# A change to a kernel

A Trainium2 kernel in Tile for eight cores. Each change is traced through the code before it is run; then its result is given, and at the end why.

## The reference

~~~python
import jax, jax.numpy as jnp
from jax import lax
import numpy as np
D_MODEL = 1024
BATCH = 1
SEQ = 1024
DEPTH = 1
CHUNK = 64
D_RNN = 1280
N_LRU_BLOCKS = 16
LRU_BLOCK = D_RNN // N_LRU_BLOCKS
CONV_WIDTH = 4
LRU_C = 8.0
N_HEADS = 16
N_KV_HEADS = 4
HEAD_DIM = 64
Q_GROUP = N_HEADS // N_KV_HEADS
WINDOW = 128
WINDOW_CHUNKS = WINDOW // CHUNK
D_ATTN = N_HEADS * HEAD_DIM
D_KV = N_KV_HEADS * HEAD_DIM
D_FF = ((-(-8 * D_MODEL // 3)) + 255) // 256 * 256
RMS_EPS = 1e-6
IN_SPLITS = [D_RNN, D_RNN, D_ATTN, D_KV, D_KV, D_MODEL, D_MODEL]
D_IN = sum(IN_SPLITS)
kernel_name = "hybrid_rglru_swa_sink_alibi_sandwich"
def rms_norm(x, g):
    xf = x.astype(jnp.float32)
    y = xf * lax.rsqrt(jnp.mean(xf * xf, axis=-1, keepdims=True) + RMS_EPS)
    return (y * g.astype(jnp.float32)).astype(x.dtype)
def _lru_combine(left, right):
    a_l, b_l = left
    a_r, b_r = right
    return a_l * a_r, a_r * b_l + b_r
def rg_lru_branch(u, conv_w, conv_b, w_rg, b_rg, w_ig, b_ig, lru_lambda):
    B, S, _ = u.shape
    u = lax.conv_general_dilated(
        u, conv_w[:, None, :].astype(u.dtype), window_strides=(1,),
        padding=[(CONV_WIDTH - 1, 0)], dimension_numbers=("NWC", "WIO", "NWC"),
        feature_group_count=D_RNN) + conv_b
    ub = u.reshape(B, S, N_LRU_BLOCKS, LRU_BLOCK)
    r = jax.nn.sigmoid(jnp.einsum("bsnc,ncd->bsnd", ub, w_rg).reshape(B, S, D_RNN) + b_rg)
    i = jax.nn.sigmoid(jnp.einsum("bsnc,ncd->bsnd", ub, w_ig).reshape(B, S, D_RNN) + b_ig)
    log_a = -LRU_C * r.astype(jnp.float32) * jax.nn.softplus(-lru_lambda.astype(jnp.float32))
    a = jnp.exp(log_a)
    b = jnp.sqrt(-jnp.expm1(2.0 * log_a)) * (i * u).astype(jnp.float32)
    _, h = lax.associative_scan(_lru_combine, (a, b), axis=1)
    return h.astype(u.dtype)
def _shift_chunks(t, s):
    if s == 0:
        return t
    pad = [(0, 0), (s, 0)] + [(0, 0)] * (t.ndim - 2)
    return jnp.pad(t, pad)[:, : t.shape[1]]
def sliding_window_sink_attention(q, k, v, attn_sinks):
    B, S, _ = q.shape
    NC = S // CHUNK
    KB = WINDOW_CHUNKS * CHUNK
    q = q.reshape(B, NC, CHUNK, N_KV_HEADS, Q_GROUP, HEAD_DIM)
    k = k.reshape(B, NC, CHUNK, N_KV_HEADS, HEAD_DIM)
    v = v.reshape(B, NC, CHUNK, N_KV_HEADS, HEAD_DIM)
    kb = jnp.concatenate([_shift_chunks(k, s) for s in reversed(range(WINDOW_CHUNKS))], axis=2)
    vb = jnp.concatenate([_shift_chunks(v, s) for s in reversed(range(WINDOW_CHUNKS))], axis=2)
    scale = HEAD_DIM ** -0.5
    scores = jnp.einsum("bcqkgd,bcskd->bckgqs", q, kb).astype(jnp.float32) * scale
    slopes = jnp.exp2(-8.0 * (jnp.arange(N_HEADS, dtype=jnp.float32) + 1.0) / N_HEADS)
    qi = jnp.arange(CHUNK)[:, None]
    kj = jnp.arange(KB)[None, :]
    dist = jnp.abs(qi + (WINDOW_CHUNKS - 1) * CHUNK - kj).astype(jnp.float32)
    alibi = (-slopes[:, None, None] * dist).reshape(N_KV_HEADS, Q_GROUP, CHUNK, KB)
    scores = scores + alibi
    src_chunk = jnp.arange(NC)[:, None] - (WINDOW_CHUNKS - 1) + kj // CHUNK
    valid = src_chunk >= 0
    scores = jnp.where(valid[None, :, None, None, None, :], scores, -jnp.inf)
    sink = jnp.broadcast_to(attn_sinks.astype(jnp.float32).reshape(1, 1, N_KV_HEADS, Q_GROUP, 1, 1),
                            scores.shape[:-1] + (1,))
    probs = jax.nn.softmax(jnp.concatenate([scores, sink], axis=-1), axis=-1)[..., :-1]
    out = jnp.einsum("bckgqs,bcskd->bcqkgd", probs.astype(v.dtype), vb)
    return out.reshape(B, S, D_ATTN)
def setup_float32(seed: int = 0) -> dict:
    key = jax.random.key(0)
    ks = jax.random.split(key, 24)
    f32 = jnp.float32
    L = DEPTH
    def nrm(k, shape, fan_in):
        return jax.random.normal(k, shape, f32) * (fan_in ** -0.5)
    def gain(k, shape):
        return 1.0 + 0.05 * jax.random.normal(k, shape, f32)
    u = jax.random.uniform(ks[9], (L, D_RNN), f32, 0.9, 0.999)
    a0 = u ** (1.0 / LRU_C)
    lru_lambda = jnp.log(a0) - jnp.log1p(-a0)
    return {
        "x": jax.random.normal(ks[0], (BATCH, SEQ, D_MODEL), f32),
        "norm_pre_mix": gain(ks[1], (L, D_MODEL)),
        "w_in": nrm(ks[2], (L, D_MODEL, D_IN), D_MODEL),
        "conv_w": nrm(ks[3], (L, CONV_WIDTH, D_RNN), CONV_WIDTH),
        "conv_b": 0.02 * jax.random.normal(ks[4], (L, D_RNN), f32),
        "w_rg": nrm(ks[5], (L, N_LRU_BLOCKS, LRU_BLOCK, LRU_BLOCK), LRU_BLOCK),
        "b_rg": 0.02 * jax.random.normal(ks[6], (L, D_RNN), f32),
        "w_ig": nrm(ks[7], (L, N_LRU_BLOCKS, LRU_BLOCK, LRU_BLOCK), LRU_BLOCK),
        "b_ig": 0.02 * jax.random.normal(ks[8], (L, D_RNN), f32),
        "lru_lambda": lru_lambda,
        "attn_sinks": 0.5 * jax.random.normal(ks[10], (L, N_HEADS), f32),
        "w_lru_br": nrm(ks[11], (L, D_RNN, D_MODEL), D_RNN),
        "w_attn_br": nrm(ks[12], (L, D_ATTN, D_MODEL), D_ATTN),
        "b_gate": 0.02 * jax.random.normal(ks[13], (L, 2 * D_MODEL), f32),
        "w_out": nrm(ks[14], (L, D_MODEL, D_MODEL), D_MODEL),
        "norm_post_mix": gain(ks[15], (L, D_MODEL)),
        "norm_pre_ffn": gain(ks[16], (L, D_MODEL)),
        "w_ffn_gate": nrm(ks[17], (L, D_MODEL, D_FF), D_MODEL),
        "w_ffn_up": nrm(ks[18], (L, D_MODEL, D_FF), D_MODEL),
        "w_ffn_down": nrm(ks[19], (L, D_FF, D_MODEL), D_FF),
        "norm_post_ffn": gain(ks[20], (L, D_MODEL)),
    }
def reference_float32(x, norm_pre_mix, w_in, conv_w, conv_b, w_rg, b_rg, w_ig, b_ig, lru_lambda,
              attn_sinks, w_lru_br, w_attn_br, b_gate, w_out, norm_post_mix,
              norm_pre_ffn, w_ffn_gate, w_ffn_up, w_ffn_down, norm_post_ffn):
    bounds = [0] + [int(c) for c in np.cumsum(IN_SPLITS)]
    for l in range(DEPTH):
        h = rms_norm(x, norm_pre_mix[l])
        proj = h @ w_in[l]
        lru_u, lru_y, q, k, v, g_lru_pre, g_attn_pre = [
            proj[..., bounds[j]:bounds[j + 1]] for j in range(len(IN_SPLITS))]
        g_lru = jax.nn.sigmoid(g_lru_pre + b_gate[l, :D_MODEL])
        g_attn = jax.nn.sigmoid(g_attn_pre + b_gate[l, D_MODEL:])
        lru_h = rg_lru_branch(lru_u, conv_w[l], conv_b[l], w_rg[l], b_rg[l],
                              w_ig[l], b_ig[l], lru_lambda[l])
        lru_out = lru_h * jax.nn.gelu(lru_y)
        attn_out = sliding_window_sink_attention(q, k, v, attn_sinks[l])
        merged = g_lru * (lru_out @ w_lru_br[l]) + g_attn * (attn_out @ w_attn_br[l])
        mix = merged @ w_out[l]
        x = x + rms_norm(mix, norm_post_mix[l])
        h = rms_norm(x, norm_pre_ffn[l])
        f = (jax.nn.silu(h @ w_ffn_gate[l]) * (h @ w_ffn_up[l])) @ w_ffn_down[l]
        x = x + rms_norm(f, norm_post_ffn[l])
    return x
_drawn_inputs = setup_float32
def setup_float32(seed=0):
    import zlib
    import numpy as np
    out = dict(_drawn_inputs(seed))
    spreads = {}
    factors = {'b_rg': 8.0, 'b_ig': 8.0, 'b_gate': 8.0}
    for name, (base, spread) in spreads.items():
        noise = np.random.default_rng([zlib.crc32(name.encode()), seed]).standard_normal(out[name].shape)
        drawn = base * np.exp(spread * noise) if base else spread * noise
        out[name] = __import__('jax').numpy.asarray(drawn.astype(out[name].dtype))
    for name, factor in factors.items():
        out[name] = (out[name] * factor).astype(out[name].dtype)
    return out
def setup_inputs():
    return {k: jnp.asarray(v).astype(jnp.bfloat16) for k, v in setup_float32(0).items()}
def reference(**inputs):
    out = reference_float32(**{k: v.astype(jnp.float32) for k, v in inputs.items()})
    return jax.tree.map(lambda v: v.astype(jnp.bfloat16), out)
~~~

## The kernel

This version passes the check below. Parts that the changes do not touch are left out, as marked.

~~~python
import numpy as np
import ml_dtypes
from concourse import mybir, bass
from concourse.libnrt import PhysicalAddress, logical_to_physical_core_id
from concourse.replica_groups import get_dma_mask_from_physical
F32 = mybir.dt.float32
BF = mybir.dt.bfloat16
ACT = mybir.ActivationFunctionType
ALU = mybir.AluOpType
AX = mybir.AxisListType
ALL = [list(range(8))]
CORES = ("core_a", "core_b", "hbm")
EPS = 1e-6
ENG = mybir.EngineType
def input_shard_spec():
    return {
        "x": (None, CORES, None),
        "conv_w": (None, None, CORES),
        "conv_b": (None, CORES),
        "b_rg": (None, CORES),
        "b_ig": (None, CORES),
        "lru_lambda": (None, CORES),
        "w_rg": (None, CORES, None, None),
        "w_ig": (None, CORES, None, None),
        "attn_sinks": (None, CORES),
    }
def kernel(tc, ins, outs):
    with tc.manual_schedule(engines={ENG.PE, ENG.Activation, ENG.DVE, ENG.SP, ENG.Pool}):
        body(tc, ins, outs)
def body(tc, ins, outs):
# ... lines 31 to 50 left out
    def sdma(dst, src, depth=4):
        i = nc.sync.dma_start(out=dst, in_=src)
        if len(stream) >= depth:
            tc.add_manual_dep(i.ins, stream[-depth].ins.name,
                              mybir.DependencyInfo(mybir.DependencyClass.Sync, mybir.DependencyReason.DATA), reason="pace")
        stream.append(i)
        return i
# ... lines 58 to 63 left out
    ):
        turn = {"big": 0, "sml": 0}
        def psbig(name):
            turn["big"] += 1
            return pp.tile([128, 1024], F32, name=name, offset=(turn["big"] - 1) % 3 * 4096)
        def bank(name, b, shape=(128, 512), dt=F32):
            return pp.tile(list(shape), dt, name=name, offset=b * 2048)
        def psml(name, shape=(128, 512), dt=F32):
            turn["sml"] += 1
            return bank(name, 6 + turn["sml"] % 2, shape, dt)
        wph = tc.sbuf_pool(name="ph1", bufs=1)
        p1 = wph.__enter__()
        def t1_(name, shape, dt, **kw):
            return p1.tile(list(shape), dt, name=name, **kw)
        win = {}
        WN = {"u0": 128, "mix": 128, "q": 128, "y0": 128, "v": 64, "g0": 128, "g1": 128}
# ... lines 80 to 86 left out
        uc0, uc1 = t1_("uc0", (128, 1024), BF), t1_("uc1", (128, 1024), BF)
        tr0 = t1_("tr0", (128, 1024), F32)
        tri1 = t1_("tri1", (64, 1024), F32)
# ... lines 90 to 93 left out
        ti0 = t1_("ti0", (128, 1024), BF)
        bb1 = t1_("bb1", (64, 1024), BF)
        a0 = t1_("a0", (128, 1024), F32)
        a1 = t1_("a1", (64, 1024), F32)
        y0, y1 = t1_("y0", (128, 1024), BF), t1_("y1", (64, 1024), BF)
        xo = cp.tile([128, 1024], BF, name="xo")
        nc.sync.dma_start(out=xo[:], in_=ins["x"][0, :, :])
        ident = cp.tile([128, 128], BF, name="ident")
        nc.scalar.dma_start(out=ident[:], in_=t_id[:, :])
        grow = cp.tile([8, 2, 128], BF, name="grow")
        nc.gpsimd.dma_start(out=grow[:, 0, :], in_=ins["norm_pre_mix"][0, :].rearrange("(k p) -> k p", p=128))
        nc.gpsimd.dma_start(out=grow[:, 1, :], in_=ins["norm_pre_ffn"][0, :].rearrange("(k p) -> k p", p=128))
        ones = cp.tile([128, 128], BF, name="ones")
        nc.gpsimd.memset(ones[:], 1.0)
        eps = cp.tile([128, 1], F32, name="eps")
        nc.vector.memset(eps[:], EPS)
        warm = cp.tile([128, 512], BF, name="warm")
# ... lines 111 to 115 left out
        dum = cp.tile([128, 1], F32, name="dum")
        def preload(func):
            nc.scalar.activation(dum[:], eps[:], func)
        preload(ACT.Sqrt)
        pid = nc.sync.partition_id()
        kvh = pid // 2
        for nm in ("v", "g0", "g1"):
            win[nm] = t1_("win_" + nm, (128, 8, WN[nm]), BF)
        def wld(nm, lo, n, start, eng=None):
            return (eng or nc.sync).dma_start(out=win[nm][:, :, lo:lo + n],
                                       in_=w_in[0, :, bass.ds(start, n)].rearrange("(k p) n -> p k n", p=128))
        wld("u0", 0, 128, pid * 160)
# ... lines 128 to 130 left out
        parf = cp.tile([128, 2, 8], F32, name="parf")
        nc.gpsimd.memset(parf[:], 0.0)
        prow = cp.tile([8, 160], BF, name="prow")
        nc.gpsimd.dma_start(out=prow[0:4, :], in_=ins["conv_w"][0, :, :])
        for j, nm in enumerate(["conv_b", "b_rg", "b_ig", "lru_lambda"]):
            nc.gpsimd.dma_start(out=prow[4 + j:5 + j, :], in_=ins[nm][0:1, :])
        sink = cp.tile([128, 1], BF, name="sink")
        def wgt_load(eng, g):
            w = ins[("w_rg", "w_ig")[g]]
            eng.dma_start(out=wgt[0:80, 2 * g, 0:80], in_=w[0, 0, :, :])
            eng.dma_start(out=wgt[80:128, 2 * g, 80:128], in_=w[0, 1, 0:48, 0:48])
            eng.dma_start(out=wgt[32:64, 2 * g + 1, 80:128], in_=w[0, 1, 48:80, 0:48])
            eng.dma_start(out=wgt[80:128, 4, 32 * g:32 * g + 32], in_=w[0, 1, 0:48, 48:80])
            eng.dma_start(out=wgt[32:64, 5, 32 * g:32 * g + 32], in_=w[0, 1, 48:80, 48:80])
        for j, nm in enumerate(("norm_post_mix", "norm_post_ffn")):
            nc.gpsimd.dma_start(out=gzt[0:1, j, :], in_=ins[nm][0:1, :])
        brow = cp.tile([2, 128], BF, name="brow")
        for j in range(2):
            nc.sync.dma_start(out=brow[j:j + 1, :], in_=ins["b_gate"][0:1, bass.ds(pid * 128 + j * 1024, 128)])
        nslope = cp.tile([128, 1], F32, name="nslope")
        nc.sync.dma_start(out=nslope[:], in_=t_slope[bass.ds(pid, 1), :].rearrange("a p -> p a"))
        erep = cp.tile([128, 128], BF, name="erep")
        nc.sync.dma_start(out=erep[:], in_=t_rep[bass.ds(pid, 1), :, :].rearrange("a p c -> (a p) c"))
        for h in range(2):
            nc.sync.dma_start(out=sink[h * 64:(h + 1) * 64, :], in_=ins["attn_sinks"][0:1, h:h + 1].broadcast_to([64, 1]))
        for g in range(2):
            wgt_load(nc.sync, g)
        dst = cp.tile([128, 2, 128], F32, name="dst")
        def rstd_of(ssq, name, bias=None, pool=cp):
            sd = pool.tile([128, 1], F32, name=name + "_sd")
            nc.scalar.activation(sd[:], ssq, ACT.Sqrt, scale=1.0 / 1024.0, bias=(bias if bias is not None else eps[:, 0:1]))
            r = pool.tile([128, 1], F32, name=name + "_r")
            nc.vector.reciprocal(r[:], sd[:])
            return r
        junk = cp.tile([128, 1024], BF, name="junk")
        ssq = cp.tile([128, 2], F32, name="ssq")
        bsq = cp.tile([128, 1], F32, name="bsq")
        nc.vector.scalar_tensor_tensor(junk[:, 512:], xo[:, 512:], 1.0, xo[:, 512:], ALU.mult, ALU.mult, accum_out=ssq[:, 0:1])
        nc.scalar.activation(junk[:, 0:512], xo[:, 0:512], ACT.Square, accum_out=ssq[:, 1:2])
        nc.vector.tensor_scalar(bsq[:], ssq[:, 0:1], 1.0 / 1024.0, EPS, ALU.mult, ALU.add)
        rs = rstd_of(ssq[:, 1:2], "n1", bias=bsq[:, 0:1])
        nc.scalar.dma_start(out=dst[:], in_=t_dist[:, :, :])
        wup = bank("wup", 4)
        for i in range(8):
            nc.tensor.matmul(wup[:], lhsT=warm[:, 0:128], rhs=warm[:], start=True, stop=True)
        gps = psml("gps", (128, 2, 8), BF)
        for j in range(2):
            nc.tensor.transpose(gps[:, j, :], grow[:, j, :], ident[0:8, 0:8])
        gcol = cp.tile([128, 2, 8], BF, name="gcol")
        nc.vector.tensor_copy(gcol[:], gps[:])
        gmix, gpre = gcol[:, 0, :], gcol[:, 1, :]
        gcf = cp.tile([128, 8], F32, name="gcf")
        nc.gpsimd.tensor_copy(gcf[:], gpre)
        NQ = 4
        KQ = 8 // NQ
        hT, xs = [], []
        xsf = t1_("xsf", (128, 8, 128), BF, tag="pT", bufs=2)[:].rearrange("p k t -> p (k t)")
        for a in range(NQ):
            x_ = xsf[:, a * KQ * 128:(a + 1) * KQ * 128]
            nc.vector.tensor_scalar(x_, xo[:, a * KQ * 128:(a + 1) * KQ * 128], rs[:, 0:1], None, ALU.mult)
            xs.append(x_)
        for a in range(NQ):
            pt = psml("pt%d" % a, (128, KQ, 128), BF)
            for k in range(KQ):
                nc.tensor.transpose(pt[:, k, :], xs[a][:, k * 128:(k + 1) * 128], ident[:])
            hlast = nc.vector.tensor_tensor(hown[a][:], pt[:], gmix[:, a * KQ:(a + 1) * KQ].unsqueeze(2).broadcast_to([128, KQ, 128]), ALU.mult)
            hT.append(p1.tile([128, 8, KQ, 128], BF, name="hT%d" % a))
        with tc.collective(replica_groups=ALL, shared_outs=[h[:] for h in hT], sems=NQ) as cc:
            s = cc.sems
            n = [cc.remote_dma_broadcast_einops(hT[a][:], hown[a][:], remote_sem=s[a], repeat="R P K F -> S P R K F")
                 for a in range(NQ)]
            for a in range(NQ):
                cc.wait_inc(s[a], n[a], acquire=[hT[a][:]])
        prp = psml("prp", (128, 2, 8), BF)
        nc.tensor.transpose(prp[:, 0, :], prow[:, 0:128], ident[0:8, 0:8])
        nc.tensor.transpose(prp[0:64, 1, :], prow[:, 96:160], ident[0:8, 0:8])
        nc.vector.tensor_copy(parf[:, 0, :], prp[:, 0, :])
        nc.vector.tensor_copy(parf[32:64, 1, :], prp[32:64, 1, :])
        bgp = psml("bgp", (128, 2), BF)
        nc.tensor.transpose(bgp[:], brow[:], ident[0:2, 0:2])
        bgf = cp.tile([128, 2], F32, name="bgf")
        nc.vector.tensor_copy(bgf[:], bgp[:])
        sc = cp.tile([128, 2, 8], F32, name="sc")
        c2 = cp.tile([128, 2, 4], F32, name="c2")
        lo = cp.tile([64, 4], F32, name="lo")
        lam = parf[:, :, 7]
        nc.vector.tensor_scalar(sc[:, :, 0], lam, -1.0, None, ALU.mult)
        nc.vector.tensor_tensor(sc[:, :, 1], sc[:, :, 0], lam, ALU.max)
        nc.scalar.activation(sc[:, :, 2], sc[:, :, 1], ACT.Exp, scale=-1.0)
        nc.scalar.activation(sc[:, :, 3], sc[:, :, 2], ACT.Ln, bias=1.0)
        nc.vector.tensor_scalar(sc[:, :, 4], sc[:, :, 0], 0.0, None, ALU.max)
        nc.vector.tensor_tensor(sc[:, :, 5], sc[:, :, 4], sc[:, :, 3], ALU.add)
        nc.vector.tensor_scalar(c2[:, :, 0], sc[:, :, 5], 4.0, None, ALU.mult)
        nc.vector.tensor_scalar(c2[:, :, 1], sc[:, :, 5], -4.0, None, ALU.mult)
        nc.vector.tensor_scalar(c2[:, :, 2:4], parf[:, :, 5:7], 0.5, None, ALU.mult)
        nc.vector.tensor_copy(lo[0:32, 0:3], c2[32:64, 1, 0:3])
        nc.vector.tensor_copy(lo[32:64, 2:3], c2[32:64, 1, 3:4])
        sinkf = cp.tile([128, 1], F32, name="sinkf")
        nc.gpsimd.tensor_copy(sinkf[:], sink[:])
        bias = cp.tile([128, 2, 128], F32, name="bias")
        bias0 = cp.tile([128, 2, 128], F32, name="bias0")
        for b in (bias, bias0):
            nc.gpsimd.tensor_scalar(b[:], dst[:], nslope[:, 0:1], 1.0, ALU.mult, ALU.mult)
        nc.gpsimd.memset(bias0[:, 0, 64:128], -1e30)
        ls1 = p1.tile([128, 1024], BF, name="ls1")
        nc.gpsimd.memset(ls1[:], 0.0)
        nc.gpsimd.memset(V2[:, 0:1, :], 0.0)
        nc.gpsimd.memset(V2[:, 8:9, :], 0.0)
        qd = wld("q", 0, 128, pid * 128 + 2560)
        tc.add_manual_dep(qd.ins, hlast.ins.name, mybir.DependencyInfo(mybir.DependencyClass.Sync, mybir.DependencyReason.DATA), reason="behind the gather")
        wld("v", 0, 64, kvh * 64 + 3840)
        wld("y0", 0, 128, pid * 160 + 1280)
        wld("g0", 0, 128, pid * 128 + 4096)
        wld("g1", 0, 128, pid * 128 + 5120)
        watt = wpd.tile([128, 8, 1024], BF, name="watt", offset=0)
        wl0 = wpd.tile([128, 8, 1024], BF, name="wl0", offset=16384)
        wl1 = wpd.tile([128, 2, 1024], BF, name="wl1", offset=32768)
        wout = wpo.tile([128, 8, 1024], BF, name="wout", offset=0)
# ... lines 249 to 255 left out
        for i in range(4):
            sdma(wout[:, 2 * i:2 * i + 2, :], ins["w_out"][0, i * 256:(i + 1) * 256, :].rearrange("(k p) n -> p k n", p=128))
        gu = [None] * 22
        NPRE = 6
        def gu_load(j, pool):
            i, which = j // 2, j % 2
            t = pool.tile([128, 8, 256], BF, name="gu%d" % j)
            src = ins[("w_ffn_gate", "w_ffn_up")[which]][0, :, i * 256:(i + 1) * 256].rearrange("(k p) n -> p k n", p=128)
            for h in range(2):
                sdma(t[:, 4 * h:4 * h + 4, :], src[:, 4 * h:4 * h + 4, :])
            gu[j] = t
        for j in range(NPRE):
            gu_load(j, wpf)
        def hrhs(k, lo_, hi_):
            return hT[k // KQ][:, lo_:hi_, k % KQ, :]
        def proj_q(ps, nm, a):
            for hf in range(2):
                for k in range(a * KQ, (a + 1) * KQ):
                    nc.tensor.matmul(ps[:, hf * 512:(hf + 1) * 512], lhsT=win[nm][:, k, :],
                                     rhs=hrhs(k, hf * 4, (hf + 1) * 4), start=(k == 0), stop=(k == 7))
        def proj(name, nm):
            ps = psbig(name)
            for hf in range(2):
                for k in range(8):
                    nc.tensor.matmul(ps[:, hf * 512:(hf + 1) * 512], lhsT=win[nm][:, k, :],
                                     rhs=hrhs(k, hf * 4, (hf + 1) * 4), start=(k == 0), stop=(k == 7))
            return ps
        psu, psm, psq = psbig("psu"), psbig("psm"), psbig("psq")
        gposts = []
        for j in range(2):
            gp = pp.tile([128, 1024], F32, name="gp%d" % j, offset=(4096, 8192)[j])
            for hf in range(2):
                nc.tensor.matmul(gp[:, hf * 512:(hf + 1) * 512], lhsT=ones[:], rhs=gz[j][:, hf * 512:(hf + 1) * 512], start=True, stop=True)
            g = cp.tile([128, 1024], BF, name="gpost%d" % j)
# ... lines 290 to 298 left out
        def conv_act(ps, r, t, acc):
            nc.scalar.activation(acc[r, :], ps[r, :], ACT.Identity, scale=parf[r, t, 3:4], bias=parf[r, t, 4:5])
        def conv_dve(ps, r, t, u, acc):
            cw = lambda k: parf[r, t, k:k + 1]
            for s in (1, 2):
                nc.vector.scalar_tensor_tensor(acc[r, s:], ps[r, 0:1024 - s], cw(3 - s), acc[r, s:], ALU.mult, ALU.add)
            nc.vector.scalar_tensor_tensor(u[r, 3:], ps[r, 0:1021], cw(0), acc[r, 3:], ALU.mult, ALU.add)
            nc.vector.tensor_copy(u[r, 0:3], acc[r, 0:3])
        R0, R1, L = slice(0, 128), slice(32, 64), slice(0, 32)
        acc1 = p1.tile([128, 1024], F32, name="acc1", tag="acc", bufs=2)
# ... lines 309 to 324 left out
        asend = p1.tile([128, 8, 128], BF, name="asend")
        gsend = p1.tile([128, 2, 8, 128], BF, name="gsend")
        sbs, nms = [], []
        def scores(bt):
            pss = psbig("pss%d" % bt)
            for ci in range(8):
                c = bt * 8 + ci
                lq = qT[:, c // 2, c % 2, :, :]
                if c % 2:
                    nc.tensor.matmul(pss[:, ci * 128:(ci + 1) * 128], lhsT=lq, rhs=kT[:, (c - 1) * 64:(c + 1) * 64], start=True, stop=True)
                else:
                    pc = max(c - 1, 0)
                    nc.tensor.matmul(pss[:, ci * 128:ci * 128 + 64], lhsT=lq, rhs=kT[:, c * 64:(c + 1) * 64], start=True, stop=True)
                    nc.tensor.matmul(pss[:, ci * 128 + 64:(ci + 1) * 128], lhsT=lq, rhs=kT[:, pc * 64:(pc + 1) * 64], start=True, stop=True)
            sb = sb_0 if bt == 0 else t1_("sb1", (128, 8, 128), F32, tag="sb", bufs=2)
            p4 = pss[:].rearrange("p (j c k) -> p j c k", j=4, c=2)
            s4 = sb[:].rearrange("p (j c) k -> p j c k", c=2)
            lo_ = 0
            if bt == 0:
                nc.vector.tensor_tensor(s4[:, 0, :, :], p4[:, 0, :, :], bias0[:], ALU.add)
                lo_ = 1
            nc.vector.tensor_tensor(s4[:, lo_:, :, :], p4[:, lo_:, :, :], bias[:].unsqueeze(1).broadcast_to([128, 4 - lo_, 2, 128]), ALU.add)
            mx = p1.tile([128, 8], F32, name="mx%d" % bt)
            nc.vector.tensor_reduce(mx[:], sb[:], axis=AX.X, op=ALU.max)
            nm = p1.tile([128, 8], F32, name="nm%d" % bt)
            nc.vector.tensor_scalar(nm[:], mx[:], sinkf[:, 0:1], -1.0, ALU.max, ALU.mult)
            nc.gpsimd.tensor_tensor(sb[:], sb[:], nm[:].unsqueeze(2).broadcast_to([128, 8, 128]), ALU.add)
            sbs.append(sb)
            nms.append(nm)
        scores(0)
        scores(1)
        def gate_mm(name, ps, w0, w1):
            for hf in range(2):
                cs = slice(hf * 512, (hf + 1) * 512)
                nc.tensor.matmul(ps[:, cs], lhsT=wgt[:, w0, :], rhs=uc0[:, cs], start=True, stop=False)
                nc.tensor.matmul(ps[:, cs], lhsT=wgt[:, w1, :], rhs=uc1[:, cs], start=False, stop=True)
        pgr, pgi, pg1 = psbig("pgr"), psbig("pgi"), psbig("pg1")
        gate_mm("r", pgr, 0, 1)
        gate_mm("i", pgi, 2, 3)
        gate_mm("1", pg1, 4, 5)
        pbs, dens = [], []
        def exps(bt):
            pb = p1.tile([128, 8, 128], BF, name="pb%d" % bt, tag="pb", bufs=2)
            den = p1.tile([128, 8], F32, name="den%d" % bt)
            es = p1.tile([128, 8], F32, name="es%d" % bt)
            nc.scalar.activation(pb[:], sbs[bt][:], ACT.Exp)
            nc.scalar.activation(es[:], nms[bt][:], ACT.Exp, bias=sinkf[:, 0:1])
            pbs.append(pb)
            dens.append((den, es))
        def pnorm(bt):
            den, es = dens[bt]
            nc.vector.tensor_reduce(den[:], pbs[bt][:], axis=AX.X, op=ALU.add)
            nc.vector.tensor_tensor(den[:], den[:], es[:], ALU.add)
            nc.vector.reciprocal(es[:], den[:])
            nc.vector.tensor_tensor(pbs[bt][:], pbs[bt][:], es[:].unsqueeze(2).broadcast_to([128, 8, 128]), ALU.mult)
        def ptrans(bt):
            ptp = psml("ptp%d" % bt, (128, 8, 128), BF)
            for ci in range(8):
                nc.tensor.transpose(ptp[:, ci, :], pbs[bt][:, ci, :], ident[:])
            pT = p1.tile([128, 8, 128], BF, name="pT%d" % bt, tag="pT", bufs=2)
            nc.vector.tensor_copy(pT[:], ptp[:])
            return pT
        def pv(bt, pT, part):
            pso = psml("pso%d%d" % (bt, part))
            for ci in range(4):
                c = bt * 8 + part * 4 + ci
                vt = V1[:, c // 2, :] if c % 2 else V2[:, c // 2, :]
                nc.tensor.matmul(pso[0:64, ci * 128:(ci + 1) * 128], lhsT=vt, rhs=pT[:, part * 4 + ci, :], start=True, stop=True)
            for h in range(2):
                o = asend[h * 64:(h + 1) * 64, 4 * bt + 2 * part:4 * bt + 2 * part + 2, :].rearrange("p s (c q) -> p (s c) q", c=2)
                i = pso[0:64, :].rearrange("p (c x) -> p c x", c=4)[:, :, h * 64:(h + 1) * 64]
                nc.scalar.activation(o, i, ACT.Copy)
        def proj_hf(ps, nm, hf, ks=range(8)):
            for k in ks:
                nc.tensor.matmul(ps[:, hf * 512:(hf + 1) * 512], lhsT=win[nm][:, k, :],
                                 rhs=hrhs(k, hf * 4, (hf + 1) * 4), start=(k == 0), stop=(k == 7))
        asq0 = p1.tile([128, 1024], F32, name="asq0", tag="acc", bufs=2)
        asq1 = p1.tile([64, 1024], F32, name="asq1", tag="acc", bufs=2)
        th1 = tri1
        s0 = p1.tile([128, 1024], BF, name="s0", tag="s", bufs=2)
        s1 = p1.tile([64, 1024], BF, name="s1", tag="s", bufs=2)
        ls0 = p1.tile([128, 1024], BF, name="ls0")
        nc.scalar.activation(tr0[:], pgr[:], ACT.Tanh, scale=0.5, bias=c2[:, 0, 2:3])
        nc.scalar.activation(ti0[:], pgi[:], ACT.Tanh, scale=0.5, bias=c2[:, 0, 3:4])
        exps(0)
        nc.scalar.activation(tri1[:], pg1[0:64, :], ACT.Tanh, scale=0.5, bias=lo[:, 2:3])
        nc.scalar.activation(a0[:], tr0[:], ACT.Exp, scale=c2[:, 0, 1:2], bias=c2[:, 0, 1:2])
        nc.gpsimd.tensor_tensor(asq0[:], a0[:], a0[:], ALU.mult)
        exps(1)
        nc.scalar.activation(tr0[:], tr0[:], ACT.Tanh, scale=c2[:, 0, 0:1], bias=c2[:, 0, 0:1])
        nc.scalar.activation(a1[R1, :], tri1[L, :], ACT.Exp, scale=lo[L, 1:2], bias=lo[L, 1:2])
        nc.gpsimd.tensor_tensor(asq1[R1, :], a1[R1, :], a1[R1, :], ALU.mult)
        nc.vector.scalar_tensor_tensor(ti0[:], ti0[:], 1.0, uc0[:], ALU.add, ALU.mult)
        pnorm(0)
        nc.vector.scalar_tensor_tensor(bb1[R1, :], tri1[R1, :], 1.0, uc1[R1, :], ALU.add, ALU.mult)
        nc.scalar.activation(th1[R1, :], tri1[L, :], ACT.Tanh, scale=lo[L, 0:1], bias=lo[L, 0:1])
        preload(ACT.Sqrt)
        pnorm(1)
        psy = proj("psy", "y0")
        psg0 = psbig("psg0")
        proj_hf(psg0, "g0", 0)
        pT0 = ptrans(0)
        proj_hf(psg0, "g0", 1)
        pT1 = ptrans(1)
        psg1 = psbig("psg1")
        pv(0, pT0, 0)
        proj_hf(psg1, "g1", 0, range(0, 2))
        pv(0, pT0, 1)
        nc.vector.scalar_tensor_tensor(tr0[:], asq0[:], 1.0, tr0[:], ALU.add, ALU.mult)
        nc.scalar.activation(s0[:], tr0[:], ACT.Sqrt, scale=0.25)
        proj_hf(psg1, "g1", 0, range(2, 4))
        pv(1, pT1, 0)
        proj_hf(psg1, "g1", 0, range(4, 6))
        pv(1, pT1, 1)
        nc.vector.scalar_tensor_tensor(th1[R1, :], asq1[R1, :], 1.0, th1[R1, :], ALU.add, ALU.mult)
        nc.vector.tensor_tensor(ti0[:], ti0[:], s0[:], ALU.mult)
        nc.vector.tensor_tensor_scan(ls0[:], a0[:], ti0[:], 0.0, ALU.mult, ALU.add)
        nc.scalar.activation(s1[R1, :], th1[R1, :], ACT.Sqrt, scale=0.25)
        preload(ACT.Gelu_apprx_tanh)
        nc.scalar.activation(y0[:], psy[:], ACT.Gelu_apprx_tanh)
        preload(ACT.Sigmoid)
        proj_hf(psg1, "g1", 0, range(6, 8))
        proj_hf(psg1, "g1", 1)
        recA = cp.tile([128, 8, 128], BF, name="recA")
        recL0 = cp.tile([128, 8, 128], BF, name="recL0")
        recL1 = cp.tile([128, 8, 128], BF, name="recL1")
        recG = [cp.tile([128, 8, 128], BF, name="recG%d" % j) for j in range(2)]
        with tc.collective(replica_groups=ALL, shared_outs=[recA[:], recL0[:], recL1[:], recG[0][:], recG[1][:]], sems=5) as cc:
            s = cc.sems
            pat = "R P S F -> S P R F"
            v8 = lambda ap: ap.rearrange("p (s t) -> p s t", s=8)
            nA = cc.remote_dma_broadcast_einops(recA[:], asend[:], remote_sem=s[0], rearrange=pat)
            nc.vector.tensor_tensor(bb1[R1, :], bb1[R1, :], s1[R1, :], ALU.mult)
            nc.vector.tensor_tensor_scan(ls1[R1, :], a1[R1, :], bb1[R1, :], 0.0, ALU.mult, ALU.add)
            nc.vector.tensor_tensor(ls1[R1, :], ls1[R1, :], y1[R1, :], ALU.mult)
            nc.vector.tensor_tensor(ls0[:], ls0[:], y0[:], ALU.mult)
            nL0 = cc.remote_dma_broadcast_einops(recL0[:], v8(ls0[:]), remote_sem=s[1], rearrange=pat)
            psr = psbig("psr")
            psA = [bank("psA0", 6), bank("psA1", 7)]
            cc.wait_inc(s[0], nA, acquire=[recA[:]])
            def psa_mm(ms):
                for m in ms:
                    for k in range(8):
                        nc.tensor.matmul(psA[m // 4][:, (m % 4) * 128:(m % 4 + 1) * 128], lhsT=watt[:, k, m * 128:(m + 1) * 128],
                                         rhs=recA[:, k, :], start=(k == 0), stop=(k == 7))
            psa_mm(range(0, 4))
            for hf in range(2):
                nc.tensor.matmul(psr[:, hf * 512:(hf + 1) * 512], lhsT=erep[:], rhs=ls1[:, hf * 512:(hf + 1) * 512], start=True, stop=True)
            psa_mm(range(4, 8))
            nc.scalar.activation(gsend[:, 0, :, :], psg0[:].rearrange("p (s t) -> p s t", s=8), ACT.Sigmoid, bias=bgf[:, 0:1])
            nc.scalar.activation(gsend[:, 1, :, :], psg1[:].rearrange("p (s t) -> p s t", s=8), ACT.Sigmoid, bias=bgf[:, 1:2])
            ls1r = p1.tile([128, 8, 128], BF, name="ls1r", tag="pb", bufs=2)
            nc.scalar.activation(ls1r[:], v8(psr[:]), ACT.Copy)
            nL1 = cc.remote_dma_broadcast_einops(recL1[:], ls1r[:], remote_sem=s[2], rearrange=pat)
            nG = [cc.remote_dma_broadcast_einops(recG[j][:], gsend[:, j, :, :], remote_sem=s[3 + j], rearrange=pat) for j in range(2)]
            cc.wait_inc(s[1], nL0, acquire=[recL0[:]])
            cc.wait_inc(s[2], nL1, acquire=[recL1[:]])
            for j in range(2):
                cc.wait_inc(s[3 + j], nG[j], acquire=[recG[j][:]])
        preload(ACT.Sqrt)
        wph.__exit__(None, None, None)
        with tc.sbuf_pool(name="ph2", bufs=1, reuse_waits="tile") as p2:
            for j in range(NPRE, 22):
                gu_load(j, p2)
            psL = [bank("psL0", 0), bank("psL1", 1)]
            rl1 = p2.tile([128, 2, 128], BF, name="rl1")
            rl1b = p2.tile([128, 2, 128], BF, name="rl1b")
            r4 = recL1[:].rearrange("p (g j) t -> p g j t", j=4)
            nc.vector.tensor_tensor(rl1[:], r4[:, :, 0, :], r4[:, :, 1, :], ALU.add)
            nc.vector.tensor_tensor(rl1b[:], r4[:, :, 2, :], r4[:, :, 3, :], ALU.add)
            nc.vector.tensor_tensor(rl1[:], rl1[:], rl1b[:], ALU.add)
            mg, t1 = [], []
            for hf in range(2):
                sl = slice(hf * 4, hf * 4 + 4)
                t = p2.tile([128, 512], F32, name="t1_%d" % hf, tag="f", bufs=4)[:].rearrange("p (m t) -> p m t", m=4)
                nc.vector.tensor_tensor(t, psA[hf][:].rearrange("p (m t) -> p m t", m=4), recG[1][:, sl, :], ALU.mult)
                t1.append(t)
            for hf in range(2):
                nc.tensor.matmul(psL[hf][:], lhsT=warm[:, 0:128], rhs=warm[:], start=True, stop=False)
            def psl_mm(ms, ks):
                for m in ms:
                    cs = slice(m * 128, (m + 1) * 128)
                    for k in ks:
                        nc.tensor.matmul(psL[m // 4][:, (m % 4) * 128:(m % 4 + 1) * 128], lhsT=(wl0[:, k, cs] if k < 8 else wl1[:, k - 8, cs]),
                                         rhs=(recL0[:, k, :] if k < 8 else rl1[:, k - 8, :]), start=False, stop=(k == 9 and m % 4 == 3))
            psl_mm(range(0, 6), range(0, 8))
            psl_mm(range(0, 4), range(8, 10))
            psl_mm(range(6, 8), range(0, 8))
            psl_mm(range(4, 8), range(8, 10))
            for hf in range(2):
                sl = slice(hf * 4, hf * 4 + 4)
                t2 = p2.tile([128, 512], F32, name="t2_%d" % hf, tag="f", bufs=4)[:].rearrange("p (m t) -> p m t", m=4)
                g = p2.tile([128, 4, 128], BF, name="mg%d" % hf)
                nc.vector.tensor_tensor(t2, psL[hf][:].rearrange("p (m t) -> p m t", m=4), recG[0][:, sl, :], ALU.mult)
                nc.vector.tensor_tensor(g[:], t1[hf], t2, ALU.add)
                mg.append(g)
            PARTS = ((0, 256), (256, 512), (512, 768), (768, 1024))
            PARTF = ((0, 512), (512, 768), (768, 1024))
            psX = [bank("psX%d" % i, 2 + i, (128, hi_ - lo_)) for i, (lo_, hi_) in enumerate(PARTS)]
            for kh in range(2):
                for i, (lo_, hi_) in enumerate(PARTS):
                    for k in range(4):
                        nc.tensor.matmul(psX[i][:], lhsT=mg[kh][:, k, :], rhs=wout[:, kh * 4 + k, lo_:hi_],
                                         start=(kh == 0 and k == 0), stop=(kh == 1 and k == 3))
            wdA = wpd.tile([128, 22, 512], BF, name="wdA", offset=0)
            wdB = wpd.tile([128, 22, 256], BF, name="wdB", offset=22 * 1024)
            wdC = p2.tile([128, 22, 256], BF, name="wdC")
# ... lines 532 to 536 left out
            H = [slice(0, 512), slice(512, 1024)]
            def part_norm(ps, gain, name, parts):
                last = len(parts) - 1
                ss = p2.tile([128, 4], F32, name=name + "_ss")
                bs = p2.tile([128, 4], F32, name=name + "_bs")
                A = p2.tile([128, 1024], F32, name=name + "_A", tag="A", bufs=1)
                for i, (lo_, hi_) in enumerate(parts):
                    nc.scalar.activation(junk[:, lo_:hi_], ps[i][:], ACT.Square, accum_out=ss[:, i:i + 1])
                    nc.vector.tensor_tensor(A[:, lo_:hi_], ps[i][:], gain[:, lo_:hi_], ALU.mult)
                    if i == 0:
                        nc.vector.tensor_scalar(bs[:, 0:1], ss[:, 0:1], 1.0 / 1024.0, EPS, ALU.mult, ALU.add)
                    elif i < last:
                        nc.vector.scalar_tensor_tensor(bs[:, i:i + 1], ss[:, i:i + 1], 1.0 / 1024.0, bs[:, i - 1:i], ALU.mult, ALU.add)
                return A, rstd_of(ss[:, last:last + 1], name, bias=bs[:, last - 1:last], pool=p2)
            A, rm = part_norm(psX, gpost, "n2", PARTS)
            xb = [p2.tile([128, 256], BF, name="xb%d" % a) for a in range(4)]
            ss2 = p2.tile([128, 4], F32, name="ss2")
            bs2 = p2.tile([128, 1], F32, name="bs2")
# ... lines 555 to 560 left out
            for a in range(4):
# ... lines 562 to 564 left out
                h = p2.tile([128, 2, 128], BF, name="h2%d" % a)
# ... lines 566 to 575 left out
            dhi = p2.tile([128, 128], BF, name="dhi")
            dlo = p2.tile([128, 128], BF, name="dlo")
            nc.vector.tensor_scalar(dhi[:], ident[:], r2[:, 0:1], None, ALU.mult)
            nc.vector.scalar_tensor_tensor(dlo[:], ident[:], r2[:, 0:1], dhi[:], ALU.mult, ALU.subtract)
            r2b = p2.tile([128, 128], F32, name="r2b")
            def spread_r2():
                psR = bank("psR", 4, (128, 128))
                nc.tensor.matmul(psR[:], lhsT=ones[:], rhs=dhi[:], start=True, stop=False)
                nc.tensor.matmul(psR[:], lhsT=ones[:], rhs=dlo[:], start=False, stop=True)
                nc.vector.tensor_copy(r2b[:], psR[:])
            preload(ACT.Silu)
            x2 = p2.tile([128, 1024], F32, name="x2")
            oall = [wpo.tile([128, 8, 512], BF, name="oall%d" % a, offset=a * 8192) for a in range(2)]
# ... lines 589 to 591 left out
            for gi, g0 in enumerate(range(0, 22, 4)):
# ... lines 593 to 606 left out
                sg = p2.tile([128, 512], F32, name="sg", tag="f", bufs=4)
                uu = p2.tile([128, 512], F32, name="uu", tag="f", bufs=4)
# ... lines 609 to 611 left out
                aT = p2.tile([128, nm_, 128], BF, name="aT%d" % gi)
# ... lines 613 to 623 left out
            ob = [p2.tile([128, 512], BF, name="ob%d" % a) for a in range(2)]
# ... lines 625 to 648 left out
~~~

## The check

Each version is built for the chip and then run in the instruction-level simulator with its race detector on. The run must end, and the outputs must be finite and agree with the reference within bounds. A version can fail by a data race, a semaphore race, a deadlock, NaN or inf, wrong values, a read of memory that it has not written, or a refusal by the build. The simulator fills memory that was never written with NaN and refuses most reads of bytes that still belong to an earlier tile. Tile gives a tile its slot at its first write; tiles of one tag take their slots in the order in which the code first writes them, while other ready work may be reordered; a deadlock over slots is found when the kernel is built.

## Change 1, to the kernel above

~~~diff
--- before.py
+++ after.py
@@ -153,8 +153,6 @@
         nc.sync.dma_start(out=erep[:], in_=t_rep[bass.ds(pid, 1), :, :].rearrange("a p c -> (a p) c"))
         for h in range(2):
             nc.sync.dma_start(out=sink[h * 64:(h + 1) * 64, :], in_=ins["attn_sinks"][0:1, h:h + 1].broadcast_to([64, 1]))
-        for g in range(2):
-            wgt_load(nc.sync, g)
         dst = cp.tile([128, 2, 128], F32, name="dst")
         def rstd_of(ssq, name, bias=None, pool=cp):
             sd = pool.tile([128, 1], F32, name=name + "_sd")
@@ -171,7 +169,7 @@
         rs = rstd_of(ssq[:, 1:2], "n1", bias=bsq[:, 0:1])
         nc.scalar.dma_start(out=dst[:], in_=t_dist[:, :, :])
         wup = bank("wup", 4)
-        for i in range(8):
+        for i in range(6):
             nc.tensor.matmul(wup[:], lhsT=warm[:, 0:128], rhs=warm[:], start=True, stop=True)
         gps = psml("gps", (128, 2, 8), BF)
         for j in range(2):
@@ -193,6 +191,8 @@
             pt = psml("pt%d" % a, (128, KQ, 128), BF)
             for k in range(KQ):
                 nc.tensor.transpose(pt[:, k, :], xs[a][:, k * 128:(k + 1) * 128], ident[:])
+            if a in (1, 3):
+                nc.tensor.matmul(wup[:], lhsT=warm[:, 0:128], rhs=warm[:], start=True, stop=True)
             hlast = nc.vector.tensor_tensor(hown[a][:], pt[:], gmix[:, a * KQ:(a + 1) * KQ].unsqueeze(2).broadcast_to([128, KQ, 128]), ALU.mult)
             hT.append(p1.tile([128, 8, KQ, 128], BF, name="hT%d" % a))
         with tc.collective(replica_groups=ALL, shared_outs=[h[:] for h in hT], sems=NQ) as cc:
@@ -220,7 +220,7 @@
         nc.scalar.activation(sc[:, :, 3], sc[:, :, 2], ACT.Ln, bias=1.0)
         nc.vector.tensor_scalar(sc[:, :, 4], sc[:, :, 0], 0.0, None, ALU.max)
         nc.vector.tensor_tensor(sc[:, :, 5], sc[:, :, 4], sc[:, :, 3], ALU.add)
-        nc.vector.tensor_scalar(c2[:, :, 0], sc[:, :, 5], 4.0, None, ALU.mult)
+        nc.vector.tensor_scalar(c2[:, :, 0], sc[:, :, 5], 2.0, None, ALU.mult)
         nc.vector.tensor_scalar(c2[:, :, 1], sc[:, :, 5], -4.0, None, ALU.mult)
         nc.vector.tensor_scalar(c2[:, :, 2:4], parf[:, :, 5:7], 0.5, None, ALU.mult)
         nc.vector.tensor_copy(lo[0:32, 0:3], c2[32:64, 1, 0:3])
@@ -242,6 +242,8 @@
         wld("y0", 0, 128, pid * 160 + 1280)
         wld("g0", 0, 128, pid * 128 + 4096)
         wld("g1", 0, 128, pid * 128 + 5120)
+        for g in range(2):
+            wgt_load(nc.sync, g)
         watt = wpd.tile([128, 8, 1024], BF, name="watt", offset=0)
         wl0 = wpd.tile([128, 8, 1024], BF, name="wl0", offset=16384)
         wl1 = wpd.tile([128, 2, 1024], BF, name="wl1", offset=32768)
@@ -409,42 +411,49 @@
         exps(0)
         nc.scalar.activation(tri1[:], pg1[0:64, :], ACT.Tanh, scale=0.5, bias=lo[:, 2:3])
         nc.scalar.activation(a0[:], tr0[:], ACT.Exp, scale=c2[:, 0, 1:2], bias=c2[:, 0, 1:2])
-        nc.gpsimd.tensor_tensor(asq0[:], a0[:], a0[:], ALU.mult)
         exps(1)
         nc.scalar.activation(tr0[:], tr0[:], ACT.Tanh, scale=c2[:, 0, 0:1], bias=c2[:, 0, 0:1])
         nc.scalar.activation(a1[R1, :], tri1[L, :], ACT.Exp, scale=lo[L, 1:2], bias=lo[L, 1:2])
-        nc.gpsimd.tensor_tensor(asq1[R1, :], a1[R1, :], a1[R1, :], ALU.mult)
-        nc.vector.scalar_tensor_tensor(ti0[:], ti0[:], 1.0, uc0[:], ALU.add, ALU.mult)
-        pnorm(0)
-        nc.vector.scalar_tensor_tensor(bb1[R1, :], tri1[R1, :], 1.0, uc1[R1, :], ALU.add, ALU.mult)
         nc.scalar.activation(th1[R1, :], tri1[L, :], ACT.Tanh, scale=lo[L, 0:1], bias=lo[L, 0:1])
         preload(ACT.Sqrt)
+        nc.scalar.activation(s0[:], tr0[:], ACT.Sqrt)
+        nc.scalar.activation(s1[R1, :], th1[R1, :], ACT.Sqrt)
+        nc.vector.scalar_tensor_tensor(ti0[:], ti0[:], 1.0, uc0[:], ALU.add, ALU.mult)
+        nc.gpsimd.tensor_tensor(asq0[:], a0[:], ti0[:], ALU.mult)
+        nc.gpsimd.tensor_tensor(ti0[:], asq0[:], ti0[:], ALU.add)
+        pnorm(0)
         pnorm(1)
         psy = proj("psy", "y0")
         psg0 = psbig("psg0")
+        pT0 = ptrans(0)
+        nc.vector.scalar_tensor_tensor(bb1[R1, :], tri1[R1, :], 1.0, uc1[R1, :], ALU.add, ALU.mult)
+        nc.gpsimd.tensor_tensor(asq1[R1, :], a1[R1, :], bb1[R1, :], ALU.mult)
+        nc.gpsimd.tensor_tensor(bb1[R1, :], asq1[R1, :], bb1[R1, :], ALU.add)
         proj_hf(psg0, "g0", 0)
-        pT0 = ptrans(0)
-        proj_hf(psg0, "g0", 1)
+        proj_hf(psg0, "g0", 1, range(0, 4))
         pT1 = ptrans(1)
+        nc.vector.tensor_tensor(ti0[:], ti0[:], s0[:], ALU.mult)
+        nc.vector.tensor_tensor_scan(ls0[:], a0[:], ti0[:], 0.0, ALU.mult, ALU.add)
+        proj_hf(psg0, "g0", 1, range(4, 8))
         psg1 = psbig("psg1")
         pv(0, pT0, 0)
         proj_hf(psg1, "g1", 0, range(0, 2))
         pv(0, pT0, 1)
-        nc.vector.scalar_tensor_tensor(tr0[:], asq0[:], 1.0, tr0[:], ALU.add, ALU.mult)
-        nc.scalar.activation(s0[:], tr0[:], ACT.Sqrt, scale=0.25)
         proj_hf(psg1, "g1", 0, range(2, 4))
         pv(1, pT1, 0)
         proj_hf(psg1, "g1", 0, range(4, 6))
         pv(1, pT1, 1)
-        nc.vector.scalar_tensor_tensor(th1[R1, :], asq1[R1, :], 1.0, th1[R1, :], ALU.add, ALU.mult)
-        nc.vector.tensor_tensor(ti0[:], ti0[:], s0[:], ALU.mult)
-        nc.vector.tensor_tensor_scan(ls0[:], a0[:], ti0[:], 0.0, ALU.mult, ALU.add)
-        nc.scalar.activation(s1[R1, :], th1[R1, :], ACT.Sqrt, scale=0.25)
         preload(ACT.Gelu_apprx_tanh)
         nc.scalar.activation(y0[:], psy[:], ACT.Gelu_apprx_tanh)
         preload(ACT.Sigmoid)
         proj_hf(psg1, "g1", 0, range(6, 8))
         proj_hf(psg1, "g1", 1)
+        nc.vector.tensor_tensor(bb1[R1, :], bb1[R1, :], s1[R1, :], ALU.mult)
+        nc.vector.tensor_tensor_scan(ls1[R1, :], a1[R1, :], bb1[R1, :], 0.0, ALU.mult, ALU.add)
+        nc.vector.tensor_tensor(ls1[R1, :], ls1[R1, :], y1[R1, :], ALU.mult)
+        nc.vector.tensor_tensor(ls0[:], ls0[:], y0[:], ALU.mult)
+        for j, pg in enumerate((psg0, psg1)):
+            nc.scalar.activation(gsend[:, j, :, :], pg[:].rearrange("p (s t) -> p s t", s=8), ACT.Sigmoid, bias=bgf[:, j:j + 1])
         recA = cp.tile([128, 8, 128], BF, name="recA")
         recL0 = cp.tile([128, 8, 128], BF, name="recL0")
         recL1 = cp.tile([128, 8, 128], BF, name="recL1")
@@ -454,11 +463,9 @@
             pat = "R P S F -> S P R F"
             v8 = lambda ap: ap.rearrange("p (s t) -> p s t", s=8)
             nA = cc.remote_dma_broadcast_einops(recA[:], asend[:], remote_sem=s[0], rearrange=pat)
-            nc.vector.tensor_tensor(bb1[R1, :], bb1[R1, :], s1[R1, :], ALU.mult)
-            nc.vector.tensor_tensor_scan(ls1[R1, :], a1[R1, :], bb1[R1, :], 0.0, ALU.mult, ALU.add)
-            nc.vector.tensor_tensor(ls1[R1, :], ls1[R1, :], y1[R1, :], ALU.mult)
-            nc.vector.tensor_tensor(ls0[:], ls0[:], y0[:], ALU.mult)
+            nG = [cc.remote_dma_broadcast_einops(recG[0][:], gsend[:, 0, :, :], remote_sem=s[3], rearrange=pat)]
             nL0 = cc.remote_dma_broadcast_einops(recL0[:], v8(ls0[:]), remote_sem=s[1], rearrange=pat)
+            nG.append(cc.remote_dma_broadcast_einops(recG[1][:], gsend[:, 1, :, :], remote_sem=s[4], rearrange=pat))
             psr = psbig("psr")
             psA = [bank("psA0", 6), bank("psA1", 7)]
             cc.wait_inc(s[0], nA, acquire=[recA[:]])
@@ -471,12 +478,9 @@
             for hf in range(2):
                 nc.tensor.matmul(psr[:, hf * 512:(hf + 1) * 512], lhsT=erep[:], rhs=ls1[:, hf * 512:(hf + 1) * 512], start=True, stop=True)
             psa_mm(range(4, 8))
-            nc.scalar.activation(gsend[:, 0, :, :], psg0[:].rearrange("p (s t) -> p s t", s=8), ACT.Sigmoid, bias=bgf[:, 0:1])
-            nc.scalar.activation(gsend[:, 1, :, :], psg1[:].rearrange("p (s t) -> p s t", s=8), ACT.Sigmoid, bias=bgf[:, 1:2])
             ls1r = p1.tile([128, 8, 128], BF, name="ls1r", tag="pb", bufs=2)
             nc.scalar.activation(ls1r[:], v8(psr[:]), ACT.Copy)
             nL1 = cc.remote_dma_broadcast_einops(recL1[:], ls1r[:], remote_sem=s[2], rearrange=pat)
-            nG = [cc.remote_dma_broadcast_einops(recG[j][:], gsend[:, j, :, :], remote_sem=s[3 + j], rearrange=pat) for j in range(2)]
             cc.wait_inc(s[1], nL0, acquire=[recL0[:]])
             cc.wait_inc(s[2], nL1, acquire=[recL1[:]])
             for j in range(2):
@@ -507,15 +511,14 @@
                     for k in ks:
                         nc.tensor.matmul(psL[m // 4][:, (m % 4) * 128:(m % 4 + 1) * 128], lhsT=(wl0[:, k, cs] if k < 8 else wl1[:, k - 8, cs]),
                                          rhs=(recL0[:, k, :] if k < 8 else rl1[:, k - 8, :]), start=False, stop=(k == 9 and m % 4 == 3))
-            psl_mm(range(0, 6), range(0, 8))
+            psl_mm(range(0, 4), range(0, 8))
             psl_mm(range(0, 4), range(8, 10))
-            psl_mm(range(6, 8), range(0, 8))
-            psl_mm(range(4, 8), range(8, 10))
+            psl_mm(range(4, 8), range(0, 10))
             for hf in range(2):
                 sl = slice(hf * 4, hf * 4 + 4)
                 t2 = p2.tile([128, 512], F32, name="t2_%d" % hf, tag="f", bufs=4)[:].rearrange("p (m t) -> p m t", m=4)
                 g = p2.tile([128, 4, 128], BF, name="mg%d" % hf)
-                nc.vector.tensor_tensor(t2, psL[hf][:].rearrange("p (m t) -> p m t", m=4), recG[0][:, sl, :], ALU.mult)
+                nc.vector.scalar_tensor_tensor(t2, psL[hf][:].rearrange("p (m t) -> p m t", m=4), 0.5, recG[0][:, sl, :], ALU.mult, ALU.mult)
                 nc.vector.tensor_tensor(g[:], t1[hf], t2, ALU.add)
                 mg.append(g)
             PARTS = ((0, 256), (256, 512), (512, 768), (768, 1024))
~~~

### Trace

1. The hunks, in order.
 - (a) The two `wgt_load(nc.sync, g)` calls leave their place after the `sink` loads. A later hunk puts them after the `g1` load.
 - (b) Warm-up matmuls into `wup` (bank 4) drop from 8 to 6.
 - (c) In the `pt` loop one `wup` matmul is added at a = 1 and one at a = 3.
 - (d) `c2[:, :, 0]` gets factor 2.0 instead of 4.0.
 - (e) `wgt_load` reappears on the sync queue.
 - (f) In the LRU block `asq0`/`asq1` change meaning, the two square roots move up and lose `scale=0.25`, `bb1` moves down, the scan into `ls0` moves up, and `psg0`'s second half is split at k = 4.
 - (g) The `ls1`/`ls0` products and both `Sigmoid` writes to `gsend` move ahead of the collective.
 - (h) The `recG` sends move up (semaphores s[3], s[4]).
 - (i) `psl_mm` is regrouped.
 - (j) `t2` gains a factor 0.5.

2. Hunks (a) and (e): is `wgt` written before its readers? Its readers in the printed lines are the `gate_mm` calls, `lhsT=wgt[:, w0, :]`, after `scores(1)`. The loads are still traced earlier than those, so the tracked DMA-to-PE dependency remains. The `q` load ahead of them on the sync queue waits on `hlast`, a VectorE instruction that needs only `xo`, `rs`, `ident` and `gcol`, none of which needs `wgt`. No cycle arises. Whatever fills the rest of `wgt` is in left-out lines.

3. Hunks (b) and (c): `wup = bank("wup", 4)` is offset 4 × 2048 = 8192. The loop's `pt` tiles come from `psml`, banks 6 and 7. The third `psbig` tile, `psq`, has offset (3 − 1) % 3 × 4096 = 8192, and `gp1` is also at 8192. Does the later `wup` write run into them? Both are first written after the gather, later in the code than a = 3, and all the matmuls are on TensorE. The Trainium skill (PSUM) says matmuls start and complete in program order, so PSUM writes land in issue order. Nothing reads `wup`. Closed.

4. Hunks (d), (f), (j), the algebra for the first 128 channels. With t = tanh of half the gate input and z = 4·sp·(1 + t), a = exp(−z). The old form used 1 − a² = tanh(z)(1 + a²). The new one has tanh(z/2), because c2 column 0 is 2·sp, and 1 − a² = tanh(z/2)(1 + a)². `s0` = sqrt(tanh(z/2)). `ti0` becomes (ti + 1)·u = 2·i·u. `asq0` = a·`ti0`, then `ti0` = (1 + a)·2·i·u, then times `s0`. That is twice b. The scan is linear, so `ls0` is twice h, and the same factor is intended for `ls1`. `t2` multiplies by 0.5 once, on `psL`, which sums both the `recL0` and `rl1` parts. The factors agree. The square root's argument is nonnegative: 1 + t ≥ 0 and sp > 0.

5. The same for the 32 remaining channels, where names share bytes. `th1 = tri1` stays, as no hunk touches it. `tri1` is [64, 1024]: rows `L` = 0:32 hold tanh for the recurrence gate, rows `R1` = 32:64 hold tanh for the input gate, both written by `nc.scalar.activation(tri1[:], pg1[0:64, :], ACT.Tanh, ...)`. Question: does every reader of `tri1[R1]` still come before the line that overwrites it?

6. The overwriting line is `nc.scalar.activation(th1[R1, :], tri1[L, :], ACT.Tanh, scale=lo[L, 0:1], bias=lo[L, 0:1])`. Before the change `bb1[R1]` was formed from `tri1[R1]` on the line above it. That line has been removed there, and the new one, `nc.vector.scalar_tensor_tensor(bb1[R1, :], tri1[R1, :], 1.0, uc1[R1, :], ALU.add, ALU.mult)`, stands after `pT0 = ptrans(0)`. So the code order is now: write tri1, overwrite rows 32:64, `s1` reads them (its own right value), then `bb1` reads rows 32:64. Dependency tracking goes by bytes and turns this into an ordered read of the newest write. It is no race and no unwritten memory, but `bb1` gets tanh(z/2) where the input gate's tanh belongs.

7. Size of the error. `lru_lambda` is drawn so that exp(−sp) = u^(1/8) with u in 0.9 to 0.999, so sp lies between 0.000125 and 0.0132. z/2 = 2·sp·(1 + t) is at most 4 × 0.0132 = 0.053. The factor 1 + tanh(z/2) is thus about 1.0 everywhere, meaning a gate of about 0.5, while the true 1 + ti spreads over roughly 0.4 to 1.6, with `b_ig` eight times wider. That hits 32 of each core's 160 channels, on all eight cores: 256 of 1280, one fifth. Through `rl1` and `wl1` it reaches every output column, and the post-mix norm does not cancel it. An estimate is an error near 0.18 of the LRU branch, perhaps several percent of the output.

8. Slots in hunk (f). Tag `acc`: `asq0` is still first written before `asq1`. Tag `s`: `s0` before `s1`. Tag `pb`: `ls1r` still takes a slot after `ptrans(0)` has read `pb0`. `pT` keeps its order. GpSimd's new operands (`a0`, `ti0`, `asq0`, `a1`, `bb1`, `asq1`) are SBUF tiles, so no PSUM access arises, and the in-place `ti0` add has identical input and output patterns. The Pool → Pool chain through `asq0` stays on the same partitions, and `asq1`'s on 32:64.

9. The split of `psg0`, half 1, into k = 0..3 and 4..7: start is at k = 0, stop at k = 7, and `ptp1` between them is in a `psml` bank (6 or 7), so no `first_mm` clears the open group. For `psbig`, the order `psy`, `psg0`, `psg1`, `psr` is unchanged, and `psr` reuses `psy`'s place after the Gelu has read it.

10. Hunks (g) and (h): `gsend[:, j]` is written from `psg0`/`psg1` after `proj_hf(psg1, "g1", 1)` and before either send. `nG[0]` uses s[3] and `nG[1]` s[4], and the waits pair s[3 + j] with nG[j]. `ls1` is complete before the `psr` matmuls, and `ls0` before `nL0`. `y1` has its writer in left-out lines, earlier than both places.

11. Hunk (i): `psL[0]` gets k 0..7 then 8..9 for m = 0..3, stopping at m = 3, k = 9. `psL[1]` gets m = 4..7 with k 0..9, stopping at m = 7, k = 9. Each (m, k) occurs once after the start matmul on the bank. Hunk (j): the `scalar_tensor_tensor` has one PSUM tensor input, which VectorE allows.

12. Weighing. Only step 6 leaves a fault. It is met on every schedule, since the order is fixed by the traced byte dependency. It produces finite numbers: `uc1` times about 1. No earlier failure of build, race or hang was found. The remaining doubt is whether the check's bounds are loose enough for a fault in one fifth of the LRU channels, which the estimate makes unlikely. The forecast is finite but wrong outputs.

Verdict before the run: it gives wrong values (chance of passing: 6 in 100).

### Result

The version gave wrong values.

~~~text
AssertionError: relative error 1.607082e-01 > 2e-2
assert 0.16070818136580142 < 0.02
~~~

## Trying a fix

Step 6 found it: `bb1` reads `tri1[R1, :]` after `th1`, the same bytes, has replaced the input-gate tanh. The relative error 1.607082e-01, against the bound 2e-2, is what wrong gates in 32 of each core's 160 channels leave. The read must come before that overwrite.

~~~diff
--- before.py
+++ after.py
@@ -415,4 +415,5 @@
         nc.scalar.activation(tr0[:], tr0[:], ACT.Tanh, scale=c2[:, 0, 0:1], bias=c2[:, 0, 0:1])
         nc.scalar.activation(a1[R1, :], tri1[L, :], ACT.Exp, scale=lo[L, 1:2], bias=lo[L, 1:2])
+        nc.vector.scalar_tensor_tensor(bb1[R1, :], tri1[R1, :], 1.0, uc1[R1, :], ALU.add, ALU.mult)
         nc.scalar.activation(th1[R1, :], tri1[L, :], ACT.Tanh, scale=lo[L, 0:1], bias=lo[L, 0:1])
         preload(ACT.Sqrt)
@@ -427,5 +428,4 @@
         psg0 = psbig("psg0")
         pT0 = ptrans(0)
-        nc.vector.scalar_tensor_tensor(bb1[R1, :], tri1[R1, :], 1.0, uc1[R1, :], ALU.add, ALU.mult)
         nc.gpsimd.tensor_tensor(asq1[R1, :], a1[R1, :], bb1[R1, :], ALU.mult)
         nc.gpsimd.tensor_tensor(bb1[R1, :], asq1[R1, :], bb1[R1, :], ALU.add)
~~~

`bb1` now takes the input gate before ScalarE overwrites it, and the two GpSimd lines still turn it into (1 + a) times that value. ScalarE waits for one VectorE instruction whose inputs `tri1` and `uc1` are ready by then, so no cycle forms. No tile is added. The factor of two agrees in both channel groups and is removed on `psL`. Some risk remains in left-out lines and in the extra bf16 rounding of `ti0` and `bb1`. Chance of passing: 92 in 100.

The patched version passed the check.

The run confirms that reading `tri1[R1, :]` before the `th1` write cures the fault; the patched version was not run on a chip. The patch gives up the later place of one `bb1` line: the `th1` activation, and the square roots behind it on ScalarE, again wait for that VectorE read. Its two GpSimd lines stay where the change put them. Any place between the `tri1` activation and the `th1` line would also do.

## Why change 1 failed

The rule comes from the code: a write through one name changes what the other name reads, and a tracked dependency orders an access by its place in the code, not by the value it was meant to take. Before the change, position protected these rows: `bb1` was formed on the line above the `th1` activation, so the overwrite had to wait for that read. A chip would compute the same wrong gate (not run).

The trace in hindsight. Step 6 decided it. Step 7's bounds recount: sp from 0.000125 to 0.0132, z/2 at most 0.053, 256 of 1280 channels. One estimate in step 7 was too low: "perhaps several percent of the output"; the message gives 16.07 percent. The doubt in step 12, whether the bounds were loose enough, is settled by the first run. The patched version moves only one `bb1` line, so its pass supports steps 4 and 8 to 11: the factor 2 with its 0.5, the moved sends and the regrouped `psl_mm` stand in it. Step 2 (the rest of `wgt`) and step 10 (the writer of `y1`) leaned on left-out lines.

To carry over. When a change moves a read later past other writes, check every alias such as `th1 = tri1` for the read tile: an overwrite through the other name between old and new place gives finite wrong values with no race reported.
